# A change to a kernel

A Trainium2 kernel in raw Bass. Each change is traced through the code before it is run; then its result is given, and at the end why.

## The inputs

From the reference program:

~~~python
D_MODEL = 1024
BATCH = 1
SEQ = 256
DEPTH = 1
GRID_W = 64
CTX_LEN = 256
N_MOD = 6
EPS = 1e-6
F_GROUPS = 8
F_GROUP_DIM = 128
F_WIDTH = F_GROUPS * F_GROUP_DIM
D_INNER = 2 * D_MODEL
HEAD_DIM = 64
N_HEADS = D_INNER // HEAD_DIM
N_GROUPS = 4
HEADS_PER_GROUP = N_HEADS // N_GROUPS
D_STATE = 128
BC_WIDTH = N_GROUPS * D_STATE
CONV_K = 5
CHUNK = 128
N_EXPERTS = 32
TOP_K = 4
D_FF = D_MODEL
SWIGLU_LIMIT = 7.0
SWIGLU_ALPHA = 1.702
MOE_BLOCK = 128
OFF_X = 0
OFF_BF = OFF_X + D_INNER
OFF_BB = OFF_BF + BC_WIDTH
OFF_DT = OFF_BB + BC_WIDTH
OFF_CF = OFF_DT + 2 * N_HEADS
OFF_CB = OFF_CF + BC_WIDTH
OFF_Z = OFF_CB + BC_WIDTH
OFF_F = OFF_Z + D_INNER
OFF_GF = OFF_F + F_WIDTH
OFF_GS = OFF_GF + D_MODEL
IN_COLS = OFF_GS + D_MODEL
XB_CH = OFF_DT
CONV_CH = XB_CH + 2 * BC_WIDTH
DEPTH_2 = 2
GROUP = D_MODEL // N_GROUPS
CHUNK_2 = 64
HGRN_HEADS = 4
GLA_HEADS = 4
GLA_KEY = GROUP // (2 * GLA_HEADS)
GLA_GATE_RANK = 16
GLA_GATE_NORM = 16.0
RWKV_HEADS = 4
RWKV_DECAY_RANK = 64
def setup_inputs(seed=0):
    out = dict(first_inputs(seed))
    for name, value in second_inputs(seed + 1).items():
        if name != "x":
            out[name + "_2"] = value
    return out
def setup_inputs(seed=0):
    import zlib
    import numpy as np
    out = dict(_drawn_inputs(seed))
    spreads = {}
    factors = {'ctx': 2.69,
     'c_ctx': 2.869,
     'conv_b': 4.05,
     'ssd_norm_w': 2.67,
     'b_router': 3.187,
     'b_gate_up': 8.0,
     'b_down': 6.454,
     'ln1_g_2': 2.701,
     'ln2_g_2': 3.417,
     'ln2_b_2': 3.505,
     'hgrn_lb_logits_2': 5.695,
     'hgrn_norm_g_2': 22.452,
     'gla_gate_b_2': 7.056,
     'gla_norm_g_2': 23.291,
     'rwkv_w2_2': 7.322,
     'rwkv_a0_2': 6.337,
     'rwkv_k_k_2': 26.453,
     'rwkv_k_a_2': 7.441,
     'rwkv_r_k_2': 5.085,
     'rwkv_lnx_g_2': 22.822,
     'rwkv_lnx_b_2': 31.46,
     'rwkv_v0_2': 8.0,
     'rwkv_v1_2': 3.509,
     'rwkv_v2_2': 3.426}
    for name, (base, spread) in spreads.items():
        noise = np.random.default_rng([zlib.crc32(name.encode()), seed]).standard_normal(out[name].shape)
        drawn = base * np.exp(spread * noise) if base else spread * noise
        out[name] = jnp.asarray(drawn.astype(out[name].dtype))
    for name, factor in factors.items():
        out[name] = (out[name] * factor).astype(out[name].dtype)
    return out
~~~

## The kernel

This version passes the check below. Parts that the changes do not touch are left out, as marked.

~~~python
import concourse.bass as bass
from concourse import mybir
from contextlib import ExitStack
import numpy as np
F32 = mybir.dt.float32
ALU = mybir.AluOpType
ACT = mybir.ActivationFunctionType
D = 1024
KT = D // 128
N = 256
NHEAD = 32
D_IN = 2048
XB = 3072
OFF_DT, OFF_CF, OFF_Z, OFF_F, OFF_GF, OFF_GS = 3072, 3136, 4160, 6208, 7232, 8256
NEXP, TOPK = 32, 4
FFE = 1408 // 128
# ... lines 17 to 32 left out
FRONT = ([("gs", m) for m in range(8)] + [("u", i) for i in range(4)] + [("z", 0), ("z", 1)]
# ... lines 34 to 86 left out
        at, where, cols = 0, {}, []
# ... lines 88 to 100 left out
    def add(at, ap, lo=0):
# ... lines 102 to 121 left out
        self.base, self.i, self.s = base, i, s
    def expert(self, n=0):
        return self.s + n if self.i is None else self.i * 2 + (self.s + n)
# ... lines 125 to 127 left out
    def at(self, per, n):
        return per * (self.base + self.s) + n if self.i is None else self.i * (2 * per) + (per * (self.base + self.s) + n)
class Count:
    def __init__(self):
        self.n, self.i, self.per, self.at = 0, None, 0, 0
    def enter(self, i, per):
        self.i, self.per, self.at = i, per, self.n
# ... lines 135 to 140 left out
def build(nc, a, out, where1, where2):
    ctx = ExitStack()
    with ctx:
# ... lines 144 to 146 left out
        def S(name):
            if name not in sems:
                sems[name] = ctx.enter_context(nc.semaphore(name))
            return sems[name]
        P = [ctx.enter_context(nc.psum_tensor(f"P{i}", [128, 512], F32)) for i in range(8)]
# ... lines 152 to 156 left out
        small = sb("small", [128, 1024])
        cs32 = sb("cs32", [128, KT, 32])
        R = sb("R", [128, 33280])
# ... lines 160 to 164 left out
        def reg(at, *dims):
            v = R[:, at:at + int(np.prod(dims))]
            if len(dims) == 2:
                v = v.rearrange("p (a b) -> p a b", a=dims[0])
            if len(dims) == 3:
                v = v.rearrange("p (a b c) -> p a b c", a=dims[0], b=dims[1])
            return v
        hT = reg(0, KT, 2 * N)
        XT = reg(4096, 4, D_IN)
# ... lines 174 to 226 left out
        most = small[:, 342:343]
# ... lines 228 to 238 left out
        CAP0 = 96
# ... lines 240 to 246 left out
        gl64 = reg(26624, 512)
        ul64 = reg(27136, 512)
        sg64 = reg(27648, 512)
        gl32 = reg(28160, 512)
        ul32 = reg(28672, 512)
        sg32 = reg(29184, 512)
        ys64 = reg(29696, 512)
        ys32 = reg(30208, 512)
# ... lines 255 to 260 left out
        iota1 = reg(30720, 1024)
        diag = reg(26624, 8, 128)
        top0 = small[:, 0:16]
        sloti = small[:, 16:24].bitcast(I32)
        wk = small[:, 24:32]
        cnt0 = small[:, 96:128]
        start0 = small[:, 128:160]
        offs = small[:, 160:256].bitcast(I32)
        tmp0 = small[:, 256:320].rearrange("p (c e) -> p c e", c=2)
# ... lines 270 to 277 left out
        sc64 = reg(0, 384)
        uc64 = reg(384, 384)
        c64 = reg(768, 384)
        c32 = reg(1152, 384)
        sc32 = reg(1536, 384)
# ... lines 283 to 288 stand in the diff
        def k2(n):
            at, w = where2[n]
# ... lines 291 to 399 left out
        START, at = {}, 0
# ... lines 401 to 421 left out
        def dense_halves(e):
            off = 128 * FFE
# ... lines 424 to 434 left out
        ACTS = ["lb_sig", "tanh_ready", "wa_sig", "cum_exp", "prev_exp", "vm_sig", "sin_ready", "hsig", "f_log", "hg_sig"]
        def scalar(name, l):
            first = [x for x in ACTS if x not in ("lb_sig", "vm_sig")]
# ... lines 438 to 451 left out
        flags = st[:, 8:10].bitcast(mybir.dt.int32)
# ... lines 453 to 471 left out
        def landed(eng, i, topk):
            for j in range(2 * topk):
                if j == 2 * topk - 1 or back_group(j, topk) != back_group(j + 1, topk):
                    eng.wait_ge(S(f"back{back_group(j, topk)}"), back_value(i, j, topk))
# ... lines 476 to 482 left out
        def visits8(eng, p):
            for s in range(2 if p else 8):
                yield Visit(8 * p, None, s)
            if p:
                with eng.Fori(0, 2) as i:
                    for s in range(2, 4):
                        yield Visit(8 * p, i, s)
                for s in range(6, 8):
# ... lines 491 to 496 stand in the diff
            return x.at(15, 3 + j - (3 if final(x) and j >= 14 else 0))
        def m_act(x, j):
            return x.at(11, 3 + j - (3 if final(x) and j >= 11 else 0))
        def later(x):
            return 2 if x.i is not None else NEXP - 1 - x.s
        def wait(eng, name, value):
            if not isinstance(value, int) or value > 0:
                eng.wait_ge(S(name), value)
        @block.sync
        def _(sp):
            cu = Count()
            def load(unit):
                slot = cu.n % 3
                if cu.n >= 3:
                    sp.wait_ge(S("unit_used"), cu.value(cu.n - 2))
                for h, (src, k, w) in enumerate(unit):
                    dst = WS[:, 2 * slot + h, 0:k * w].rearrange("p (k c) -> p k c", k=k)
                    sp.dma_start(dst, src).then_inc(S(f"w_loaded{slot}"), 16)
                cu.n += 1
            def m_load(x, j, u, e):
                slot, value = x.unit(j)
                for h, (src, k, w) in enumerate(m_units(e)[u]):
                    sp.dma_start(half(slot, h)[:, 0:k * w].rearrange("p (k c) -> p k c", k=k), src)\
                        .then_inc(S(f"m_load{slot}"), 16)
            def m_sweep(p):
                v0 = Visit(8 * p, None, 0)
                wait(sp, "m_pe", 88 * p)
                if p == 0:
                    sp.wait_ge(S("unit_used"), max(n for n in range(cu.n) if n % 3 == 0) + 1)
                m_load(v0, -2, 0, 0)
# ... lines 527 to 534 stand in the diff
                        sp.wait_ge(S("m_pe"), x.at(11, -9 + 4))
                    m_load(x, 0, 2, e)
                    if first and p == 0:
                        sp.wait_ge(S("mm_free"), START["out1"] + 4)
                    if not first:
                        sp.wait_ge(S("m_pe"), x.at(11, -9 + 8))
                    m_load(x, 1, 3, e)
                    m_load(x, 2, 4, e)
                    if not first:
# ... lines 544 to 553 stand in the diff
                        sp.wait_ge(S("m_pe"), m_pe(x, 4))
                        m_load(x, 8, 8, e)
                    else:
                        sp.wait_ge(S("m_pe"), x.at(11, -9 + 10))
                        m_load(x, 4, 6, e)
                        sp.wait_ge(S("m_pe"), x.at(11, -9 + 11))
                        m_load(x, 5, 7, e)
                        sp.wait_ge(S("m_pe"), m_pe(x, 2))
# ... lines 562 to 569 left out
            def a_sweep(p):
                v0 = Visit(NEXP * p, None, 0)
                wait(sp, "a_pool", v0.at(18, 0))
# ... lines 573 to 635 left out
        def _(pe):
            cu, tick, ffc = Count(), Count(), Count()
            ident = k1("ident")
            def mm(out, lhsT, rhs, start=True, stop=True):
                return nc.tensor.matmul(out, lhsT, rhs, start=start, stop=stop, skip_group_check=True)
            def turn(out, in_):
                return nc.tensor.transpose(out, in_, ident[0:in_.shape[0], 0:in_.shape[0]])
# ... lines 643 to 928 left out
            def router(i, ne, src):
# ... lines 930 to 941 left out
                wtok, lg, msk, keep = routing(ne)
# ... lines 943 to 947 left out
            def place(b, q, p, rows):
# ... lines 949 to 958 left out
            def m_sweep(p):
                def wcol(slot, k, w):
                    return half(slot, k // 4)[:, w * (k % 4):w * (k % 4) + w]
                def loaded(x, j):
# ... lines 963 to 973 stand in the diff
                            k = r + 4 * (q // 2)
                            last = mm(bank[32 * q:32 * q + 32, 0:w], xg[:, k, 64:96], wcol(slots[q % 2], k, w), r == 0, r == 3)
                    last.then_inc(S("m_pe"), 1)
                v0 = Visit(8 * p, None, 0)
                slots = [loaded(v0, -2), loaded(v0, -1)]
                pe.wait_ge(S("m_xg"), v0.at(1, 1))
                wide(P[0], XG2[:, 0], slots, 512)
                narrow(P[1], XG2[:, 0], slots, 512)
                for x in visits8(pe, p):
                    xg, xn = XG2[:, x.s % 2], XG2[:, (x.s + 1) % 2]
                    first = x.i is None and x.s == 0
# ... lines 985 to 999 stand in the diff
                        pe.wait_ge(S("m_dve"), x.at(15, 3 - 15 + 11) if not first else x.at(15, 1))
                        wide(P[0], xn, g, 512)
                    if not first:
                        pe.wait_ge(S("m_dve"), x.at(15, 3 - 15 + 14))
                        pe.wait_ge(S("m_act"), x.at(11, 3 - 11 + 7))
                    pe.wait_ge(S("m_dve"), m_dve(x, 8))
# ... lines 1006 to 1019 stand in the diff
                            pe.wait_ge(S("m_dve"), x.at(15, 2))
                        narrow(P[1], xn, g, 512)
                    for d in range(3):
                        slot = loaded(x, 6 + d - (2 if final(x) else 0))
                        if d == 0:
                            pe.wait_ge(S("m_act"), m_act(x, 7))
                            pe.wait_ge(S("m_dve"), m_dve(x, 10))
                            if not first:
                                pe.wait_ge(S("m_dve"), x.at(15, 3 - 15 + 15))
                        def wrow(kk, n):
                            return half(slot, kk // 2)[:, D * (kk % 2) + 512 * n:D * (kk % 2) + 512 * n + 512]
                        nk = min(4, FFE - 4 * d)
# ... lines 1032 to 1039 stand in the diff
                                    c0 = 512 + 64 * kk + 32 * d if d < 2 else 960 + 32 * kk
                                    last = mm(P[7][32 * q:32 * q + 32, :], aT[:, c0:c0 + 32], wrow(kk, q % 2),
                                              d + r == 0, d == 2 and kk + 2 >= nk)
                        last.then_inc(S("m_pe"), 1)
                pe.wait_ge(S("m_dve"), 120 * (p + 1))
                pe.wait_ge(S("m_act"), 88 * (p + 1))
            def a_sweep(p):
                def wcol(slot, k):
                    return half(slot, k // 4)[:, 512 * (k % 4):512 * (k % 4) + 512]
                def wrow(k, n):
                    return half(4 + k // 4, k % 4 // 2)[:, D * (k % 2) + 512 * n:D * (k % 2) + 512 * n + 512]
                def wide(bank, xg, s0):
                    for k in range(KT):
                        for t in range(2):
                            last = mm(bank[64 * t:64 * t + 64, :], xg[:, k, 0:64], wcol(s0 + t, k), k == 0, k == KT - 1)
                    return last
                def narrow(bank, xg, s0):
                    for r in range(4):
                        for q in range(4):
                            k = r + 4 * (q // 2)
                            last = mm(bank[32 * q:32 * q + 32, :], xg[:, k, 64:96], wcol(s0 + q % 2, k), r == 0, r == 3)
                    return last
# ... lines 1062 to 1076 left out
                for x in visits(pe, p):
                    xg = XG2[:, x.s % 2]
# ... lines 1079 to 1100 left out
                    for k in range(KT):
                        for t in range(2):
                            c0 = 128 * (k % 4) + 64 * (k // 4)
# ... lines 1104 to 1107 left out
                    for r in range(4):
                        for q in range(4):
                            k = r + 4 * (q // 2)
                            c0 = 64 * (k % 4) + 32 * (k // 4)
# ... lines 1112 to 1125 left out
            def dense(rhs):
                nf = FFE
                for e in range(2):
                    first = ffc.n
                    for u in range((nf + 1) // 2):
                        n = unit()
                        w = 128 * min(2, nf - 2 * u)
                        for j in range(2 * u, min(2 * u + 2, nf)):
                            if ffc.n >= 4:
                                pe.wait_ge(S("ff_free"), first + j - 3 if j >= 4 else first)
                            for h in range(2):
                                for k in range(KT):
                                    c0 = k * w + 128 * (j % 2)
# ... lines 1139 to 1436 left out
            def mark(ins, name):
                c = counts.setdefault(name, Count())
                c.n += 1
                ins.then_inc(S(name), 1)
                eng.wait_ge(S(name), c.value(c.n))
# ... lines 1442 to 1446 left out
        def _(dve):
# ... lines 1448 to 1450 left out
            def V(ins):
                mark(ins, "dve")
# ... lines 1453 to 1459 left out
            def tt(out, a_, b_, op=ALU.mult):
                return v.tensor_tensor(out=out, in0=a_, in1=b_, op=op)
            def ts(out, in_, s1, s2, op0=ALU.mult, op1=ALU.add):
                return v.tensor_scalar(out, in_, s1, s2, op0, op1)
            def stt(out, in0, s, in1, op0=ALU.mult, op1=ALU.mult):
                return v.scalar_tensor_tensor(out=out, in0=in0, scalar=s, in1=in1, op0=op0, op1=op1)
# ... lines 1466 to 1638 left out
            def router(i, ne, topk):
                wtok, lg, msk, keep = routing(ne)
                gt, eq, pre = (rt[:, k, 0:2 * ne].rearrange("p (c e) -> p c e", c=2) for k in range(3))
                def wide(x):
                    return x.to_broadcast([128, 2, ne])
# ... lines 1644 to 1663 left out
            def weights(i, ne):
                wtok, lg, msk, keep = routing(ne)
                gt, e_ = (rt[:, k, 0:2 * ne].rearrange("p (c e) -> p c e", c=2) for k in (0, 3))
                dve.wait_ge(S("lg_exp"), 2 * i + 2)
                V(tt(gt, msk, e_))
# ... lines 1669 to 1674 stand in the diff
                sel, val = tmp0[:, 0, 0:ne], tmp0[:, 1, 0:ne]
                for p in range(1, 3):
                    V(ts(sel, cnt, float(CAP0 * p), None, ALU.is_gt, ALU.bypass))
                    V(ts(val, cnt, -float(CAP0), float(CAP0 * p), ALU.add, ALU.min))
                    V(stt(val, val, -float(N * topk), start, ALU.add, ALU.add))
                    V(tt(val, val, sel))
                    V(ts(offs[:, 32 * p:32 * p + ne], val, float(N * topk), None, ALU.add, ALU.bypass))
                V(v.reduce_max(most, cnt, mybir.AxisListType.X))
                mark(ts(flags[:, i:i + 1], most, float(CAP0), None, ALU.is_gt, ALU.bypass), "cnt_ready")
            def slots(i, ne, topk):
                wtok, lg, msk, keep = routing(ne)
                key = pair(32, ne)
                n, b = ready(f"rkn{i}")
                cnt, start = cnt0[:, 0:ne], start0[:, 0:ne]
                V(v.tensor_copy(cnt, b[:, 64:64 + ne]))
# ... lines 1690 to 1695 stand in the diff
                for c in range(2):
                    V(v.max(out=top0[:, 8 * c:8 * c + 8], in_=key[:, c, :]))
                dve.wait_ge(S("pool_set"), 2 + 2 * i)
                for q in range(topk):
                    cols = slice(256 * q, 256 * q + 256)
                    for c in range(2):
                        V(ts(Gs[:, c, cols], iota1[:, cols], top0[:, 8 * c:8 * c + 1], None, ALU.is_equal, ALU.bypass))
                        for k in range(1, topk):
                            ins = stt(Gs[:, c, cols], iota1[:, cols], top0[:, 8 * c + k:8 * c + k + 1], Gs[:, c, cols],
                                      ALU.is_equal, ALU.add)
                            if c and k == topk - 1:
                                mark(ins, "G_half")
# ... lines 1708 to 1718 stand in the diff
                mark(v.memset(st[:, 14:15], 0.0), "slots_ready")
            def a_sweep(p):
                def step(ins, name, value):
                    ins.then_inc(S(name), 1)
                    dve.wait_ge(S(name), value)
                def gate64(x, n):
# ... lines 1725 to 1727 left out
                    ts(gl64, gl64, 7.0, None, ALU.min, ALU.bypass).then_inc(S("a_gl64"), 1)
                def gate32(x, n):
# ... lines 1730 to 1733 left out
                    ts(g, g, 7.0, None, ALU.min, ALU.bypass).then_inc(S("a_gl32"), 1)
# ... lines 1735 to 1741 left out
                for x in visits(dve, p):
# ... lines 1743 to 1766 left out
                    v.tensor_copy(ys64, P[6][:, :]).then_inc(S("a_y64f"), 1)
                    dve.wait_ge(S("a_shy"), x.at(1, 1))
                    tt(ys32[0:64, :], P[7][0:64, :], ys32[0:64, :], ALU.add).then_inc(S("a_y32f"), 1)
            def combine(i, topk, rows, c, k):
                j = c * topk + k
                if j == 0 or back_group(j, topk) != back_group(j - 1, topk):
# ... lines 1773 to 1780 stand in the diff
                lo32 = slice(0, 64)
                v0 = Visit(8 * p, None, 0)
                dve.wait_ge(S("m_act"), v0.at(11, 1))
                op(tt(gl64, P[0][:, :], sg64), 1)
                dve.wait_ge(S("m_act"), v0.at(11, 2))
                op(tt(gl32[lo32, :], P[1][lo32, :], gl32[lo32, :], ALU.add), 2)
                own(v0.at(15, 2))
# ... lines 1788 to 1820 stand in the diff
                        dve.wait_ge(S("m_act"), m_act(x, 10))
# ... lines 1822 to 1830 stand in the diff
                    for j in range(FFE):
                        b = P[j % 4]
# ... lines 1833 to 1843 left out
            for c in range(2):
                dve.wait_ge(S(f"back{back_group(c * TOPK, TOPK)}"), back_value(0, c * TOPK, TOPK))
                first = back[:, c * TOPK, :]
# ... lines 1847 to 2143 left out
        def _(act_):
            mark, note = marker(act_)
            roots = [0]
            def fn(out, in_, f, **kw):
                return nc.scalar.activation(out, in_, f, **kw)
# ... lines 2149 to 2305 left out
            def a_sweep(p):
# ... lines 2307 to 2313 left out
                def gate_sig(x, n):
                    act_.wait_ge(S("a_gl32"), x.at(1, n + 1))
                    fn(sg32[0:64, :], gl32[0:64, :], ACT.Sigmoid, scale=1.702).then_inc(S("a_sg32"), 1)
# ... lines 2317 to 2324 left out
                for x in visits(act_, p):
                    act_.wait_ge(S("a_u32"), x.at(1, 1))
                    fn(ul32[0:64, :], P[3][64:128, :], ACT.Copy).then_inc(S("a_shu"), 1)
                    act_.wait_ge(S("a_t32"), x.at(1, 1))
                    fn(aT32, P[5][:, 0:256], ACT.Copy).then_inc(S("a_t32c"), 1)
# ... lines 2330 to 2332 left out
                        gate_sig(x, 1)
                    act_.wait_ge(S("a_yfree"), x.at(1, 1))
# ... lines 2335 to 2342 stand in the diff
                op(fn(sg64, P[0][:, :], ACT.Sigmoid))
                act_.wait_ge(S("m_pe"), v0.at(11, 2))
                op(fn(gl32[lo, :], P[1][hi, :], ACT.Copy))
# ... lines 2346 to 2373 stand in the diff
                    act_.wait_ge(S("ff_free"), n + 1)
                    mark(fn(sg[:, j % 2, :], gl[:, j % 2, :], ACT.Sigmoid), "sg_ready")
# ... lines 2376 to 2384 left out
            def project(l, upto):
                while held[0] < 32 * l + upto:
# ... lines 2387 to 2389 left out
                    fn(PT[0:w, ORDER2[j], :], P[j % 2][0:w, 0:N], ACT.Copy).then_inc(S("p_free"), 1)
                    held[0] += 1
                    act_.wait_ge(S("p_free"), held[0])
            def tiles(name):
                return FILL[name][1] // KT
            for l in range(2):
                project(l, 5)
                if l:
                    act_.wait_ge(S("lb_diff"), 1)
                    mark(fn(lbc[:, 0:2], lbc[:, 0:2], ACT.Sigmoid), "scalar_step")
                act_.wait_ge(S("vector_step"), mixed("rw_shift", l))
# ... lines 2401 to 2408 left out
                project(l, tiles("kk"))
# ... lines 2410 to 2514 left out
        def _(pool):
# ... lines 2516 to 2519 left out
            def tt(out, a_, b_, op=ALU.mult):
                return g_.tensor_tensor(out=out, in0=a_, in1=b_, op=op)
# ... lines 2522 to 2550 left out
            for i, (d, step, c, g) in enumerate(SSD):
                hs = slice(32 * d + 8 * g, 32 * d + 8 * g + 8)
                xg = XT[:, c, 512 * g:512 * g + 512].rearrange("p (h e) -> p h e", h=8)
# ... lines 2554 to 2577 left out
            def a_sweep(p):
                def offset(e):
                    return pool.value_load(offs[0:1, bass.ds(e + 32 * p, 1)], min_val=0, max_val=NEXP * 32)
                def turn(value):
                    wait(pool, "a_pool", value)
                    pool.sem_inc(S("a_pool"), 1)
                def spread(x, w, c0):
                    big, low = bias64[w], bias32[w]
# ... lines 2586 to 2588 left out
                def columns(x, n, before):
                    off = offset(x.expert(n))
# ... lines 2591 to 2609 left out
                for x in visits(pool, p):
# ... lines 2611 to 2620 left out
                    off = offset(x.expert(0))
# ... lines 2622 to 2631 left out
            def m_sweep(p):
                def offset(e):
                    return pool.value_load(offs[0:1, bass.ds(e + 32 * p, 1)], min_val=0, max_val=2 * N)
                def columns(x, n):
                    off = offset(x.expert(n))
                    g_.tensor_copy(XG2[:, (x.s + n) % 2], XSm[:, :, bass.ds(off, CAP0)]).then_inc(S("m_xg"), 1)
                    pool.wait_ge(S("m_xg"), x.at(1, n + 1))
                if p == 0:
                    pool.wait_ge(S("cnt_ready"), 2)
                    pool.wait_ge(S("mm_free"), START["xm"] + 4)
                v0 = Visit(8 * p, None, 0)
                wait(pool, "m_pe", 88 * p)
                columns(v0, 0)
                if p == 0:
                    pool.wait_ge(S("mm_free"), START["xm"] + 8)
                columns(v0, 1)
                for x in visits8(pool, p):
# ... lines 2649 to 2669 stand in the diff
                for n in range(2 * FFE):
                    j = n % FFE
                    pool.wait_ge(S("ff_free"), n + 1)
# ... lines 2673 to 2680 left out
            pool.dma_start(posi, a["positions_2"].to_broadcast([128, N])).then_inc(S("consts2"), 16)
            small_weights(0)
            for l in range(2):
# ... lines 2684 to 2725 left out
                else:
                    pool.dma_start(wr[:, :, 0:8], a["moe_router_2"][0].rearrange("(k p) e -> p k e", p=128))\
                        .then_inc(S("router"), 16)
                    pool.dma_start(grow, a["ln2_g_2"][1:2, :].to_broadcast([128, D])).then_inc(S("router"), 16)
                if l:
                    mark(g_.iota(iota1[:, 0:512], [[1, 512]], base=1, channel_multiplier=0, allow_small_or_imprecise_dtypes=True),
                         "pool_set")
                    pool.wait_ge(S("mm_free"), START["ht1"] + 4)
                    pool.dma_start(brow2, a["ln2_b_2"][1:2, :].to_broadcast([128, D])).then_inc(S("router"), 16)
                    mark(g_.memset(XSm[:, :, 2 * N:MROWS], 0.0), "pool_set")
                    sweeps(pool, m_sweep, 1, lambda: bring_back(1, 2, backm), lambda: landed(pool, 1, 2),
                           lambda: bring_back(1, 2, backm, True))
                else:
                    dense()
def kernel(**inputs):
    import concourse.bacc as bacc
    from concourse.bass_utils import run_bass_kernel_spmd
    nc = bacc.Bacc("TRN2", target_bir_lowering=False, num_devices=1)
    (c1, where1), (c2, where2) = constants()
# ... lines 2745 to 2755 left out
~~~

## The check

Each version is built for the chip and then run in the instruction-level simulator with its race detector on. The run must end, and the outputs must be finite and agree with the reference within bounds. A version can fail by a data race, a semaphore race, a deadlock, NaN or inf, wrong values, a read of memory that it has not written, or a refusal by the build. The simulator fills memory that was never written with NaN and refuses most reads of bytes that still belong to an earlier tile.

## Change 1, to the kernel above

~~~diff
--- before.py
+++ after.py
@@ -283,6 +283,14 @@
         uc32 = reg(31744, 384)
         aT = reg(32128, 1056)
         rows0 = nc.dram_tensor("expert_rows", (ROWS, D), F32, kind="Internal").ap()
+        SPAN = 288
+        CAP64 = 64
+        BIG = 5
+        rows1 = nc.dram_tensor("expert_rows_m", (8 * SPAN, D), F32, kind="Internal").ap()
+        key2 = small[:, 48:64].rearrange("p (c e) -> p c e", c=2)
+        top2 = small[:, 64:80]
+        code = small[:, 80:88]
+        ranked = small[:, 88:96]
         PT = reg(2048, 32, N)
         mixT = reg(10240, KT, N)
         C2 = reg(12288, a["const2"].shape[1])
@@ -491,6 +499,12 @@
                     yield Visit(8 * p, None, s)
         def final(x):
             return x.i is None and x.s == 7
+        def little(x, n=0):
+            return x.base == 0 and x.i is None and x.s + n >= BIG
+        def m_out(x):
+            if x.base:
+                return x.at(64, 64) - 32 * (8 - BIG)
+            return 64 * (x.s + 1) - 32 * max(0, x.s + 1 - BIG)
         def m_pe(x, j):
             return x.at(11, 2 + j - (final(x) and (1 if 6 <= j <= 7 else 2 if j >= 9 else 0)))
         def m_dve(x, j):
@@ -527,8 +541,14 @@
                 if p == 0:
                     sp.wait_ge(S("unit_used"), max(n for n in range(cu.n) if n % 3 == 1) + 1)
                 m_load(v0, -1, 1, 0)
+                def ordered(r):
+                    return sp.value_load(offs[0:1, bass.ds(r + 8, 1)], min_val=0, max_val=7)
                 for x in visits8(sp, p):
-                    e, first = x.expert(), x.i is None and x.s == 0
+                    first = x.i is None and x.s == 0
+                    if first and p == 0:
+                        e = 0
+                    else:
+                        e = ordered(x.expert())
                     if first and p == 0:
                         sp.wait_ge(S("unit_used"), max(n for n in range(cu.n) if n % 3 == 2) + 1)
                     if not first:
@@ -544,10 +564,13 @@
                         sp.wait_ge(S("m_pe"), x.at(11, -9 + 9))
                     m_load(x, 3, 5, e)
                     if not final(x):
+                        if first and p == 0:
+                            sp.wait_ge(S("cnt_ready"), 2)
+                        nxt = ordered(x.expert(1))
                         sp.wait_ge(S("m_pe"), x.at(11, -9 + 10 if not first else 2))
-                        m_load(x, 4, 0, x.expert(1))
+                        m_load(x, 4, 0, nxt)
                         sp.wait_ge(S("m_pe"), x.at(11, -9 + 11))
-                        m_load(x, 5, 1, x.expert(1))
+                        m_load(x, 5, 1, nxt)
                         sp.wait_ge(S("m_pe"), m_pe(x, 2))
                         m_load(x, 6, 6, e)
                         m_load(x, 7, 7, e)
@@ -963,11 +986,11 @@
                     slot, value = x.unit(j)
                     pe.wait_ge(S(f"m_load{slot}"), value)
                     return slot
-                def wide(bank, xg, slots, w):
+                def wide(bank, xg, slots, w, steps=1):
                     for k in range(KT):
                         for t in range(2):
                             last = mm(bank[64 * t:64 * t + 64, 0:w], xg[:, k, 0:64], wcol(slots[t], k, w), k == 0, k == KT - 1)
-                    last.then_inc(S("m_pe"), 1)
+                    last.then_inc(S("m_pe"), steps)
                 def narrow(bank, xg, slots, w):
                     for r in range(4):
                         for q in range(4):
@@ -985,15 +1008,18 @@
                     b = [loaded(x, 0), loaded(x, 1)]
                     if not first:
                         pe.wait_ge(S("m_dve"), x.at(15, 3 - 15 + 5))
-                    wide(P[2], xg, b, 512)
-                    if not first:
-                        pe.wait_ge(S("m_dve"), x.at(15, 3 - 15 + 6))
-                    narrow(P[3], xg, b, 512)
+                    low = not little(x)
+                    wide(P[2], xg, b, 512, 1 if low else 2)
+                    if low:
+                        if not first:
+                            pe.wait_ge(S("m_dve"), x.at(15, 3 - 15 + 6))
+                        narrow(P[3], xg, b, 512)
                     c = [loaded(x, 2), loaded(x, 3)]
                     pe.wait_ge(S("m_dve"), m_dve(x, 1))
-                    wide(P[2], xg, c, 384)
-                    pe.wait_ge(S("m_dve"), m_dve(x, 2))
-                    narrow(P[3], xg, c, 384)
+                    wide(P[2], xg, c, 384, 1 if low else 2)
+                    if low:
+                        pe.wait_ge(S("m_dve"), m_dve(x, 2))
+                        narrow(P[3], xg, c, 384)
                     if not final(x):
                         g = [loaded(x, 4), loaded(x, 5)]
                         pe.wait_ge(S("m_xg"), x.at(1, 2))
@@ -1006,14 +1032,16 @@
                     for j in range(4):
                         last = turn(P[4][:, 128 * j:128 * j + 128], ul64[:, 128 * j:128 * j + 128])
                     last.then_inc(S("m_pe"), 1)
-                    for j in range(4):
-                        turn(P[5][:, 64 * j:64 * j + 64], ul32[0:64, 128 * j:128 * j + 128])
+                    if low:
+                        for j in range(4):
+                            turn(P[5][:, 64 * j:64 * j + 64], ul32[0:64, 128 * j:128 * j + 128])
                     for j in range(3):
-                        turn(P[5][:, 256 + 64 * j:320 + 64 * j], c64[0:64, 128 * j:128 * j + 128])
-                    for j in range(3):
-                        last = turn(P[6][:, 32 * j:32 * j + 32], c32[0:32, 128 * j:128 * j + 128])
-                    last.then_inc(S("m_pe"), 1)
-                    if not final(x):
+                        last = turn(P[5][:, 256 + 64 * j:320 + 64 * j], c64[0:64, 128 * j:128 * j + 128])
+                    if low:
+                        for j in range(3):
+                            last = turn(P[6][:, 32 * j:32 * j + 32], c32[0:32, 128 * j:128 * j + 128])
+                    last.then_inc(S("m_pe"), 2 if little(x, 1) and not final(x) else 1)
+                    if not final(x) and not little(x, 1):
                         if not first:
                             pe.wait_ge(S("m_dve"), x.at(15, 3 - 15 + 12))
                         else:
@@ -1032,8 +1060,9 @@
                         for kk in range(nk):
                             c0 = 128 * kk + 64 * d if d < 2 else 768 + 64 * kk
                             for t in range(2):
-                                mm(P[6][64 * t:64 * t + 64, :], aT[:, c0:c0 + 64], wrow(kk, t), d + kk == 0, d == 2 and kk == nk - 1)
-                        for r in range(2):
+                                last = mm(P[6][64 * t:64 * t + 64, :], aT[:, c0:c0 + 64], wrow(kk, t),
+                                          d + kk == 0, d == 2 and kk == nk - 1)
+                        for r in range(2 if low else 0):
                             for q in range(4):
                                 kk = r + 2 * (q // 2)
                                 if kk < nk:
@@ -1669,6 +1698,32 @@
                 V(v.reduce_sum(den, gt, mybir.AxisListType.X))
                 V(v.reciprocal(den, den))
                 V(tt(wtok, gt, den.unsqueeze(2).to_broadcast([128, 2, ne])))
+            def ordered():
+                whole = 12582912.0
+                cnt, start = cnt0[:, 0:8], start0[:, 0:8]
+                e_, n_, at, top = (tmp0[:, k // 2, 8 * (k % 2):8 * (k % 2) + 8] for k in range(4))
+                V(ts(e_, iota1[:, 0:8], 1024.0, -1024.0))
+                V(tt(code, start, e_, ALU.add))
+                V(stt(code, cnt, 8192.0, code, ALU.mult, ALU.add))
+                V(v.memset(code[:, 0:1], 512.0 * 8192))
+                V(v.max(out=ranked, in_=code))
+                V(ts(n_, ranked, -4095.5, 1.0 / 8192, ALU.add, ALU.mult))
+                V(ts(n_, n_, whole, -whole, ALU.add, ALU.add))
+                V(stt(at, n_, -8192.0, ranked, ALU.mult, ALU.add))
+                V(ts(e_, at, -511.5, 1.0 / 1024, ALU.add, ALU.mult))
+                V(ts(e_, e_, whole, -whole, ALU.add, ALU.add))
+                V(stt(at, e_, -1024.0, at, ALU.mult, ALU.add))
+                V(v.tensor_copy(offs[:, 8:16], e_))
+                V(ts(e_, e_, float(SPAN), None, ALU.mult, ALU.bypass))
+                for p in range(3):
+                    for ranks, size in ((slice(0, BIG), CAP0), (slice(BIG, 8), CAP64)):
+                        base = float(size + CAP0 * (p - 1) if p else 0)
+                        V(ts(offs[:, 32 * p:32 * p + 8][:, ranks], at[:, ranks], base, float(2 * N), ALU.add, ALU.min))
+                        V(ts(offs[:, 32 * p + 16:32 * p + 24][:, ranks], e_[:, ranks], base, None, ALU.add, ALU.bypass))
+                V(v.reduce_max(most, cnt, mybir.AxisListType.X))
+                V(ts(top[:, 0:1], most, float(CAP0), None, ALU.is_gt, ALU.bypass))
+                V(ts(top[:, 1:2], n_[:, BIG:BIG + 1], float(CAP64), None, ALU.is_gt, ALU.bypass))
+                mark(tt(flags[:, 1:2], top[:, 0:1], top[:, 1:2], ALU.max), "cnt_ready")
             def spans(i, ne, topk):
                 cnt, start = cnt0[:, 0:ne], start0[:, 0:ne]
                 V(v.tensor_copy(offs[:, 0:ne], start))
@@ -1690,6 +1745,10 @@
                 V(tt(cnt, cnt, b[:, 64 + ne:64 + 2 * ne], ALU.add))
                 V(v.tensor_tensor_scan(start, k1("ones")[:, 0:ne], cnt, 0.0, ALU.mult, ALU.add))
                 V(tt(start, start, cnt, ALU.subtract))
+                if i:
+                    V(ts(code, iota1[:, 0:8], float(SPAN), -float(SPAN)))
+                    V(tt(key2, b[:, 0:2 * ne].rearrange("p (c e) -> p c e", c=2),
+                         code.unsqueeze(1).to_broadcast([128, 2, ne]), ALU.add))
                 F(n, tt(key, b[:, 0:2 * ne].rearrange("p (c e) -> p c e", c=2),
                         start.unsqueeze(1).to_broadcast([128, 2, ne]), ALU.add))
                 V(tt(key, key, msk))
@@ -1708,11 +1767,19 @@
                             else:
                                 V(ins)
                     if q == 1:
-                        spans(i, ne, topk)
+                        if i:
+                            ordered()
+                        else:
+                            spans(i, ne, topk)
                 weights(i, ne)
                 sel = tmp0[:, 0, 0:ne]
+                if i:
+                    V(tt(key2, key2, msk))
+                    for c in range(2):
+                        V(v.max(out=top2[:, 8 * c:8 * c + 8], in_=key2[:, c, :]))
+                place = top2 if i else top0
                 for c in range(2):
-                    V(ts(sloti[:, topk * c:topk * c + topk], top0[:, 8 * c:8 * c + topk], -1.0, None, ALU.add, ALU.bypass))
+                    V(ts(sloti[:, topk * c:topk * c + topk], place[:, 8 * c:8 * c + topk], -1.0, None, ALU.add, ALU.bypass))
                     for k in range(topk):
                         V(stt(sel, key[:, c, :], top0[:, 8 * c + k:8 * c + k + 1], wtok[:, c, :], ALU.is_equal, ALU.mult))
                         V(v.reduce_sum(wk[:, topk * c + k:topk * c + k + 1], sel, mybir.AxisListType.X))
@@ -1773,8 +1840,8 @@
                     dve.wait_ge(S(f"back{back_group(j, topk)}"), back_value(i, j, topk))
                 return stt(rows[:, c * topk, :], rows[:, j, :], wk[:, j:j + 1], rows[:, c * topk, :], ALU.mult, ALU.add)
             def m_sweep(p):
-                def op(ins, value):
-                    ins.then_inc(S("m_dve"), 1)
+                def op(ins, value, to=None):
+                    ins.then_inc(S("m_dve"), (to or value) - value + 1)
                     return value
                 def own(value):
                     dve.wait_ge(S("m_dve"), value)
@@ -1788,33 +1855,38 @@
                 dve.wait_ge(S("m_act"), v0.at(11, 3))
                 op(tt(gl32[lo32, :], gl32[lo32, :], sg32[lo32, :]), 3)
                 for x in visits8(dve, p):
+                    low = not little(x)
                     own(x.at(15, 3))
                     dve.wait_ge(S("m_pe"), m_pe(x, 1))
-                    op(tt(ul64, P[2][:, :], gl64), 1)
-                    dve.wait_ge(S("m_act"), m_act(x, 1))
-                    op(tt(ul32[lo32, :], P[3][lo32, :], ul32[lo32, :], ALU.add), 2)
-                    own(m_dve(x, 2))
-                    op(tt(ul32[lo32, :], ul32[lo32, :], gl32[lo32, :]), 3)
+                    op(tt(ul64, P[2][:, :], gl64), 1, 1 if low else 3)
+                    if low:
+                        dve.wait_ge(S("m_act"), m_act(x, 1))
+                        op(tt(ul32[lo32, :], P[3][lo32, :], ul32[lo32, :], ALU.add), 2)
+                        own(m_dve(x, 2))
+                        op(tt(ul32[lo32, :], ul32[lo32, :], gl32[lo32, :]), 3)
                     dve.wait_ge(S("m_act"), m_act(x, 2))
                     op(tt(c64[lo32, :], P[2][lo32, 0:384], sc64[lo32, :]), 4)
                     own(m_dve(x, 4))
                     dve.wait_ge(S("m_act"), m_act(x, 3))
-                    op(tt(c64[lo32, :], c64[lo32, :], uc64[lo32, :]), 5)
-                    dve.wait_ge(S("m_act"), m_act(x, 4))
-                    op(tt(c32[lo32, :], P[3][lo32, 0:384], c32[lo32, :], ALU.add), 6)
-                    own(m_dve(x, 6))
-                    dve.wait_ge(S("m_act"), m_act(x, 5))
-                    op(tt(c32[0:32, :], c32[0:32, :], sc32[0:32, :]), 7)
-                    own(m_dve(x, 7))
-                    dve.wait_ge(S("m_act"), m_act(x, 6))
-                    op(tt(c32[0:32, :], c32[0:32, :], uc32[0:32, :]), 8)
+                    op(tt(c64[lo32, :], c64[lo32, :], uc64[lo32, :]), 5, 5 if low else 8)
+                    if low:
+                        dve.wait_ge(S("m_act"), m_act(x, 4))
+                        op(tt(c32[lo32, :], P[3][lo32, 0:384], c32[lo32, :], ALU.add), 6)
+                        own(m_dve(x, 6))
+                        dve.wait_ge(S("m_act"), m_act(x, 5))
+                        op(tt(c32[0:32, :], c32[0:32, :], sc32[0:32, :]), 7)
+                        own(m_dve(x, 7))
+                        dve.wait_ge(S("m_act"), m_act(x, 6))
+                        op(tt(c32[0:32, :], c32[0:32, :], uc32[0:32, :]), 8)
                     dve.wait_ge(S("m_pe"), m_pe(x, 6))
-                    op(v.tensor_copy(aT[:, 0:512], P[4][:, :]), 9)
-                    dve.wait_ge(S("m_pe"), m_pe(x, 7))
-                    op(v.tensor_copy(aT[:, 960:1056], P[6][:, 0:96]), 10)
+                    op(v.tensor_copy(aT[:, 0:512], P[4][:, :]), 9, 9 if low else 10)
+                    if low:
+                        dve.wait_ge(S("m_pe"), m_pe(x, 7))
+                        op(v.tensor_copy(aT[:, 960:1056], P[6][:, 0:96]), 10)
                     if not final(x):
                         dve.wait_ge(S("m_act"), m_act(x, 8))
-                        op(tt(gl64, P[0][:, :], sg64), 11)
+                        op(tt(gl64, P[0][:, :], sg64), 11, 13 if little(x, 1) else 11)
+                    if not final(x) and not little(x, 1):
                         dve.wait_ge(S("m_act"), m_act(x, 9))
                         op(tt(gl32[lo32, :], P[1][lo32, :], gl32[lo32, :], ALU.add), 12)
                         own(m_dve(x, 12))
@@ -1822,9 +1894,10 @@
                         op(tt(gl32[lo32, :], gl32[lo32, :], sg32[lo32, :]), 13)
                     wait(dve, "m_yfree", x.at(1, 0))
                     dve.wait_ge(S("m_pe"), m_pe(x, 11))
-                    op(v.tensor_copy(ys64, P[6][:, :]), 14)
-                    dve.wait_ge(S("m_act"), m_act(x, 11))
-                    op(tt(ys32[lo32, :], P[7][lo32, :], ys32[lo32, :], ALU.add), 15)
+                    op(v.tensor_copy(ys64, P[6][:, :]), 14, 14 if low else 15)
+                    if low:
+                        dve.wait_ge(S("m_act"), m_act(x, 11))
+                        op(tt(ys32[lo32, :], P[7][lo32, :], ys32[lo32, :], ALU.add), 15)
             ffc = Count()
             def dense():
                 for e in range(2):
@@ -2335,8 +2408,8 @@
                     act_.wait_ge(S("a_d32"), x.at(1, 1))
                     fn(ys32[0:64, :], P[7][64:128, :], ACT.Copy).then_inc(S("a_shy"), 1)
             def m_sweep(p):
-                def op(ins):
-                    ins.then_inc(S("m_act"), 1)
+                def op(ins, steps=1):
+                    ins.then_inc(S("m_act"), steps)
                 hi, lo = slice(64, 128), slice(0, 64)
                 v0 = Visit(8 * p, None, 0)
                 act_.wait_ge(S("m_pe"), v0.at(11, 1))
@@ -2346,28 +2419,34 @@
                 act_.wait_ge(S("m_dve"), v0.at(15, 2))
                 op(fn(sg32[lo, :], gl32[lo, :], ACT.Sigmoid))
                 for x in visits8(act_, p):
-                    act_.wait_ge(S("m_pe"), m_pe(x, 2))
-                    op(fn(ul32[lo, :], P[3][hi, :], ACT.Copy))
+                    low = not little(x)
+                    if low:
+                        act_.wait_ge(S("m_pe"), m_pe(x, 2))
+                        op(fn(ul32[lo, :], P[3][hi, :], ACT.Copy))
                     act_.wait_ge(S("m_pe"), m_pe(x, 3))
-                    op(fn(sc64[lo, :], P[2][lo, 0:384], ACT.Sigmoid))
-                    op(fn(uc64[lo, :], P[2][hi, 0:384], ACT.Copy))
-                    act_.wait_ge(S("m_pe"), m_pe(x, 4))
-                    op(fn(c32[lo, :], P[3][hi, 0:384], ACT.Copy))
-                    act_.wait_ge(S("m_dve"), m_dve(x, 6))
-                    op(fn(sc32[0:32, :], c32[0:32, :], ACT.Sigmoid))
-                    op(fn(uc32[0:32, :], c32[32:64, :], ACT.Copy))
+                    op(fn(sc64[lo, :], P[2][lo, 0:384], ACT.Sigmoid), 1 if low else 2)
+                    op(fn(uc64[lo, :], P[2][hi, 0:384], ACT.Copy), 1 if low else 4)
+                    if low:
+                        act_.wait_ge(S("m_pe"), m_pe(x, 4))
+                        op(fn(c32[lo, :], P[3][hi, 0:384], ACT.Copy))
+                        act_.wait_ge(S("m_dve"), m_dve(x, 6))
+                        op(fn(sc32[0:32, :], c32[0:32, :], ACT.Sigmoid))
+                        op(fn(uc32[0:32, :], c32[32:64, :], ACT.Copy))
                     act_.wait_ge(S("m_pe"), m_pe(x, 7))
-                    op(fn(aT[:, 512:960], P[5][:, 0:448], ACT.Copy))
+                    used = slice(0 if low else 256, 448)
+                    op(fn(aT[:, 512:960][:, used], P[5][:, used], ACT.Copy), 2 if final(x) and not low else 1)
                     if not final(x):
                         act_.wait_ge(S("m_pe"), m_pe(x, 5))
-                        op(fn(sg64, P[0][:, :], ACT.Sigmoid))
+                        op(fn(sg64, P[0][:, :], ACT.Sigmoid), (3 if low else 4) if little(x, 1) else 1)
+                    if not final(x) and not little(x, 1):
                         act_.wait_ge(S("m_pe"), m_pe(x, 8))
                         op(fn(gl32[lo, :], P[1][hi, :], ACT.Copy))
                         act_.wait_ge(S("m_dve"), m_dve(x, 12))
                         op(fn(sg32[lo, :], gl32[lo, :], ACT.Sigmoid))
-                    wait(act_, "m_yfree", x.at(1, 0))
-                    act_.wait_ge(S("m_pe"), m_pe(x, 11))
-                    op(fn(ys32[lo, :], P[7][hi, :], ACT.Copy))
+                    if low:
+                        wait(act_, "m_yfree", x.at(1, 0))
+                        act_.wait_ge(S("m_pe"), m_pe(x, 11))
+                        op(fn(ys32[lo, :], P[7][hi, :], ACT.Copy))
             def dense():
                 for n in range(2 * FFE):
                     j = n % FFE
@@ -2649,21 +2728,23 @@
                     if x.i is not None or x.s < 6:
                         pool.wait_ge(S("m_pe"), m_pe(x, 4))
                         columns(x, 2)
-                    off = offset(x.expert(0))
+                    off = pool.value_load(offs[0:1, bass.ds(x.expert(0) + 32 * p + 16, 1)], min_val=0, max_val=8 * SPAN - CAP0)
                     pool.wait_ge(S("m_dve"), m_dve(x, 14))
                     for h in range(2):
-                        pool.dma_start(rows0[bass.ds(off, 64), 512 * h:512 * h + 512], ys64[64 * h:64 * h + 64, :])\
+                        pool.dma_start(rows1[bass.ds(off, 64), 512 * h:512 * h + 512], ys64[64 * h:64 * h + 64, :])\
                             .then_inc(S("m_yout"), 16)
-                    pool.wait_ge(S("m_dve"), m_dve(x, 15))
-                    for h in range(2):
-                        pool.dma_start(rows0[bass.ds(off + 64, 32), 512 * h:512 * h + 512], ys32[32 * h:32 * h + 32, :])\
-                            .then_inc(S("m_yout"), 16)
-                    pool.wait_ge(S("m_yout"), x.at(64, 64))
+                    if not little(x):
+                        pool.wait_ge(S("m_dve"), m_dve(x, 15))
+                        for h in range(2):
+                            pool.dma_start(rows1[bass.ds(off + 64, 32), 512 * h:512 * h + 512], ys32[32 * h:32 * h + 32, :])\
+                                .then_inc(S("m_yout"), 16)
+                    pool.wait_ge(S("m_yout"), m_out(x))
                     pool.sem_inc(S("m_yfree"), 1)
             def bring_back(i, topk, rows, anew=False):
+                src = rows1 if i else rows0[0:N * topk, :]
                 pool.wait_ge(S("slots_ready"), i + 1)
                 for j in range(2 * topk):
-                    g_.indirect_dma_start(rows[:, j, :], None, rows0[0:N * topk, :],
+                    g_.indirect_dma_start(rows[:, j, :], None, src,
                                           bass.IndirectOffsetOnAxis(ap=sloti[:, j:j + 1], axis=0))\
                         .then_inc(S(f"redone{i}" if anew else f"back{back_group(j, topk)}"), 16)
             def dense():
~~~

### Trace

1. Diff inventory.
- Names: `SPAN`=288, `CAP64`=64, `BIG`=5; DRAM `rows1` of 2304 rows; `key2`, `top2`, `code`, `ranked` in `small[48:96]`.
- Helpers `little`, `m_out`.
- SP: expert number read from `offs[8:16]`, plus a `cnt_ready` wait.
- PE: `wide(..., steps)`; P3, P5, P6, P7 and P1 work skipped for small visits.
- DVE: `ordered()` replaces `spans` for i=1; `key2`/`top2` feed `sloti`.
- DVE and ACT `m_sweep`: skipped instructions with larger increments on `m_dve`, `m_act`.
- Pool: destination from `offs[32p+16..]`, `m_yout` totals, gather source `rows1`.

2. `small` columns. With ne=32 `key = pair(32, ne)` starts at column 32, and `cnt0` starts at 96; with ne=8 a two-chunk key needs 16 columns, 32:48. The new names fill 48:96 without meeting each other, `cnt0` or `top0`. `pair` and `routing` are left out.

3. Decode in `ordered()`. `iota1[:,0:8]` is 1..8, so `e_` = 1024e. `code` = start + 1024e + 8192·cnt, at most about 2^21+7680, with expert 0 forced to 2^22; all exact in fp32. `n_`: the remainder r is 0..7680, and (r−4095.5)/8192 lies in −0.49994..0.4376, so adding and subtracting 12582912 rounds to n. `e_`: start is 0..512, and (start−511.5)/1024 lies in −0.4995..0.0005, rounding to e. `at` becomes start. `v.max` yields eight descending values, so rank 0 is expert 0 and ranks 1..7 descend by count. Closed by the arithmetic.

4. Coverage. Base is 0 for p=0, then 96/192 (big) or 64/160 (small). Big ranks cover 288 rows, small 256; a token contributes one row per expert, so counts stay ≤256. Destination maximum is 7·288+192=2208, equal to `8*SPAN-CAP0`; 2208+96=2304 ends exactly at the tensor. Spans never overlap. The flag is max>96 or `n_[5]`>64, and `n_[5]` is the largest of ranks 5..7. Sound.

5. `offs` indices: order 8..15, sources 32p..32p+7, destinations 32p+16..32p+23, highest 87 of 96. The pool reads sources and destinations by rank; SP reads `bass.ds(r + 8, 1)`. Both are indexed by rank consistently. SP's first visit uses e=0, true because code[0] was forced to the top; SP waits `cnt_ready` ≥2 before its first `ordered(x.expert(1))`, and the mark sits after every `offs` write, each fenced by `V`. Could that wait deadlock? SP next waited for `m_pe` anyway, which needs `m_xg`, which the pool issues after `cnt_ready` 2. No new cycle.

6. `sloti`. `key2` = rank+288e masked; `key` = rank+start. Both increase with expert (rank ≤256<288), so `top2` and `top0` list the same expert at the same k and `wk` stays paired. Row is 288e+rank−1, written at `e_*288`+local. Agrees.

7. `m_pe` counts. Visit s starts at 11s+2. Small s=5: wide P2 +2 (2), wide +2 (4), gate wide +1 (5), P4 turns +1 (6), P5 turns +2 (8), three downs (11). s=4 (low, next small): the four single steps, gate wide, P4, then the turns +2, three downs: 11. s=7: 2+2+1+1+3=9. Total 2+77+9=88, matching the constant. Each raised increment rides on the last matmul of its group, and the skill's TensorE page says matmuls complete in program order.

8. `m_dve`. Small: 1→3 (+3), 4, 5→8 (+4), 9→10 (+2), 11→13 (+3), 14→15 (+2): 15. s=4: 11→13 is +3, then 14 and 15 singly. s=7: 3+1+4+2+2=12. Total 3+105+12=120, matching `120 * (p + 1)`.

9. `m_act`. s=5, 6: 2+4+1+4=11. s=4: seven, sg64 +3, ys32 +1: 11. s=7: 2+4+2=8. Total 3+77+8=88. Agrees.

10. Do early jumps release a bank too soon? PE's second wide into P2 waits `m_dve(x, 1)`, the only reader of the first. The next visit's P2 write waits previous step 5, whose DVE instruction waited `m_act` 3, covering both ACT reads. P4/P5/P6 reuse waits previous step 14 and `m_act` 7: step 14 reads P6, and `m_act` 7 is reached by the `aT` copy. `aT` reads for small visits are 0:512 and 768:960; DVE writes the first, ACT `[256:448]` of P5 the second. All bytes come from the current visit's transposes. `m_act` 11 fires early with sg64, but only a low DVE visit waits on it. DVE's lo and ACT's hi reads of P2 lie in different quadrants. Pool's `columns(x, 2)` waits `m_pe(x, 4)`, reached by the c-wide, the last read of that half of `XG2`. Closed.

11. `m_yout`. Big +64, small +32: 5·64+3·32=416; `m_out` at s=7 is 512−96=416, and for p=1 s=0 it is 512+64−96=480=416+64. ACT drops its `m_yfree` wait only where it does not write `ys32`; DVE keeps its own for `ys64`.

12. `V(ts(code, iota1[:, 0:8], ...))` stands before `dve.wait_ge(S("pool_set"), 2 + 2 * i)`. Does something else order it after the pool's second `iota`? The pool's `mark` waits for the `iota` to finish; only afterwards does the pool issue the `brow2` load with `router`. `brow2` is the ln2 bias for layer 1, and `ready("rkn1")` follows routing. So a wait on the full `router` total before routing orders the read transitively. The DVE's `router` wait is left out; the chain is plausible but not printed.

13. First gather from `rows1`. If the flag were set, a gather before the extra sweeps would touch unwritten rows, unlike reused `rows0`. `sweeps` is left out, and the flag depends on the counts: average 64, with the rank-5 count (fifth of seven) needing to exceed 64, or any expert exceeding 96. Without the flag every gathered row was written in sweep 0.

14. Operands: `tt(key2, b...)` has one PSUM input, and it precedes `F`, so the bank is still held. `max` runs on 8 values. The sources of the DMAs into `rows1` are SBUF. `m_units(e)` already took register expressions in the `Fori` sweep. Legal as far as printed.

15. Weighing. All semaphore totals close at 88, 120, 88 and 416. The riskiest access is the `iota1` read before `pool_set`, closed by the pool's own wait on `iota` before the `brow2` load, provided routing follows that load; second is the unwritten-row gather under a set flag. Neither is shown to fail, so a pass is forecast, with a data race as the main alternative.

Verdict before the run: it passes the check (chance of passing: 70 in 100).

### Result

The version failed with a data race.

~~~text
RaceCondition: Single-core race (core 0)
READ(R) without proper synchronization with prior op WRITE(R) which is Pool instruction #635, but this READ is only synchronized with Pool instructions through #632.
Prior Instruction I-28520 :  PL Iota out=[dt.float32@R_set+30720:[[33280, 128], [1, 512]]] pattern=[[1, 512]] base=1 channel_multiplier=0  update:S[pool_set]++1
Current Instruction I-20923 : DVE TensorScalarPtr wait:S[dve]>=556 out=[dt.float32@small_set+80:[[1024, 128], [1, 8]]] in=[dt.float32@R_set+30720:[[33280, 128], [1, 8]], 288, -288] op0=AluOpType.mult reverse0=False op1=AluOpType.add reverse1=False apply_transpose=False is_tensor_scalar_addr=False is_scalar_tensor_tensor=False is_tensor_tensor_scan=False negate_second_output=False  update:S[dve]++1
~~~

## Trying a fix

Step 12 raised this read and wrongly closed it. The current instruction, I-20923, is `V(ts(code, iota1[:, 0:8], float(SPAN), -float(SPAN)))` in `slots`: it writes `small` column 80 with operands 288 and -288. The prior write, I-28520, is the Pool's second `iota`, Pool instruction 635, at `R` column 30720; the DVE is ordered only through 632. The added line stands before `dve.wait_ge(S("pool_set"), 2 + 2 * i)`, and no `router` wait orders it. A repair must supply 1..8 with ordering. A scan of `k1("ones")`, already read two lines earlier, needs no Pool at all. The `iota1` read in `ordered()` follows the wait and stays.

~~~diff
--- before.py
+++ after.py
@@ -1747,5 +1747,6 @@
                 V(tt(start, start, cnt, ALU.subtract))
                 if i:
-                    V(ts(code, iota1[:, 0:8], float(SPAN), -float(SPAN)))
+                    V(v.tensor_tensor_scan(code, k1("ones")[:, 0:ne], k1("ones")[:, 0:ne], 0.0, ALU.mult, ALU.add))
+                    V(ts(code, code, float(SPAN), -float(SPAN)))
                     V(tt(key2, b[:, 0:2 * ne].rearrange("p (c e) -> p c e", c=2),
                          code.unsqueeze(1).to_broadcast([128, 2, ne]), ALU.add))
~~~

The scan of ones gives 1..8, and the scaling gives 0, 288, up to 2016, exactly as before. Both instructions are fenced by `V`, so `code` is ordered and the early read of `iota1` is gone. No cross-engine count changes; only the DVE's own count grows, through its counter. The remaining risk is a second fault that the race hid, such as a gather of unwritten `rows1` rows under a set flag. Chance of passing: 77 in 100.

The patched version passed the check.

The pass confirms that taking `iota1` out of the early step cures the race; the patched version was not run on a chip. It adds no cross-engine wait, only one more DVE instruction. The cause says the `k1("ones")` scan stands "two lines earlier"; it stands three above. The `rows1` gather under a set flag may be another place to mend, which `sweeps`, left out, would decide; the pass does not prove it safe.

## Why change 1 failed

The deciding rule is the code's own fence: in `slots`, `dve.wait_ge(S("pool_set"), 2 + 2 * i)` stood above the older `iota1` reads and protected them. The Trainium skill's overview page says that engines run in parallel and that unsynchronized concurrent access to one memory is a real hazard. On a chip a stale read could put wrong offsets into `key2` and `sloti`; whether timing would expose it was not run.

The trace in hindsight. Step 12 went wrong: it found the right read and writer, then closed on a chain through `brow2` and `router` that it called "plausible but not printed". The printed code gave the safer reading, since the new read sits above the consumer's own fence. Step 15 then repeated the chain as what "closed" the access.

Step 13's second risk was fairly put: with the flag set, a first gather can likely reach unwritten rows of `rows1`, though `sweeps` is left out. The patched version leaves that as it was. The semaphore totals 88, 120, 88 and 416 recount correctly.

To carry over. When a change adds a read of a buffer that another engine rewrites, check whether the new read stands above the wait that guards the older reads, and accept another ordering only where the code shows the waits that make it.
